# A change to a kernel

A Trainium2 kernel in Tile. Each change is traced through the code before it is run; then its result is given, and at the end why.

## The inputs

From the reference program:

~~~python
D_MODEL = 1024
BATCH = 1
SEQ = 2048
DEPTH = 1
GLA_HEADS = 4
GLA_DK = D_MODEL // 16
GLA_DV = D_MODEL // 8
GLA_WIDTH = GLA_HEADS * GLA_DV
GLA_GATE_RANK = 16
GLA_GATE_TAU = 16.0
GLA_CHUNK = 64
SWA_Q_HEADS = 8
SWA_KV_HEADS = 2
SWA_HEAD_DIM = D_MODEL // 16
SWA_WIDTH = SWA_Q_HEADS * SWA_HEAD_DIM
WINDOW = 128
SWA_BLOCK = 128
ROPE_THETA = 10000.0
RMS_EPS = 1e-6
D_MIX = GLA_WIDTH + SWA_WIDTH
COL_SIZES = (
    GLA_HEADS * GLA_DK,
    GLA_HEADS * GLA_DK,
    GLA_WIDTH,
    GLA_GATE_RANK,
    GLA_WIDTH,
    SWA_WIDTH,
    SWA_KV_HEADS * SWA_HEAD_DIM,
    SWA_KV_HEADS * SWA_HEAD_DIM,
    SWA_WIDTH,
)
D_IN = (4 * GLA_HEADS * GLA_DK // 2) + 2 * GLA_WIDTH + GLA_GATE_RANK + 2 * SWA_WIDTH + 2 * SWA_KV_HEADS * SWA_HEAD_DIM
kernel_name = "hymba_gla_swa_sink_adaln"
_drawn_inputs = setup_inputs
def setup_inputs(seed: int = 0) -> dict:
    key = jax.random.key(seed)
    ks = jax.random.split(key, 16)
    f32 = jnp.float32
    x = jax.random.normal(ks[0], (BATCH, SEQ, D_MODEL), f32)
    c = jax.random.normal(ks[1], (BATCH, D_MODEL), f32)
    offsets = jax.random.randint(ks[2], (BATCH, 1), 0, 4096, dtype=jnp.int32)
    positions = jnp.arange(SEQ, dtype=jnp.int32)[None, :] + offsets
    w_ada = jax.random.normal(ks[3], (DEPTH, D_MODEL, 3 * D_MODEL), f32) * (0.5 * D_MODEL ** -0.5)
    gate_bias = jnp.concatenate([jnp.zeros((2 * D_MODEL,), f32), jnp.ones((D_MODEL,), f32)])
    b_ada = gate_bias[None, :] + 0.02 * jax.random.normal(ks[4], (DEPTH, 3 * D_MODEL), f32)
    g_norm = 1.0 + 0.02 * jax.random.normal(ks[5], (DEPTH, D_MODEL), f32)
    w_in = jax.random.normal(ks[6], (DEPTH, D_MODEL, D_IN), f32) * (D_MODEL ** -0.5)
    w_decay = jax.random.normal(ks[7], (DEPTH, GLA_GATE_RANK, GLA_HEADS * GLA_DK), f32) * (GLA_GATE_RANK ** -0.5)
    b_decay = 0.1 * jax.random.normal(ks[8], (DEPTH, GLA_HEADS * GLA_DK), f32)
    g_gla_head = 1.0 + 0.02 * jax.random.normal(ks[9], (DEPTH, GLA_WIDTH), f32)
    sinks = 0.5 * jax.random.normal(ks[10], (DEPTH, SWA_Q_HEADS), f32)
    w_out = jax.random.normal(ks[11], (DEPTH, D_MIX, D_MODEL), f32) * (D_MIX ** -0.5)
    g_final = 1.0 + 0.02 * jax.random.normal(ks[12], (D_MODEL,), f32)
    return {"x": x, "c": c, "positions": positions, "w_ada": w_ada, "b_ada": b_ada,
            "g_norm": g_norm, "w_in": w_in, "w_decay": w_decay, "b_decay": b_decay,
            "g_gla_head": g_gla_head, "sinks": sinks, "w_out": w_out, "g_final": g_final}
def setup_inputs(seed=0):
    import zlib
    import numpy as np
    out = dict(_drawn_inputs(seed))
    spreads = {}
    factors = {'g_norm': 2.837, 'b_decay': 2.716, 'g_gla_head': 21.148, 'sinks': 64.0, 'g_final': 8.244}
    for name, (base, spread) in spreads.items():
        noise = np.random.default_rng([zlib.crc32(name.encode()), seed]).standard_normal(out[name].shape)
        drawn = base * np.exp(spread * noise) if base else spread * noise
        out[name] = __import__('jax').numpy.asarray(drawn.astype(out[name].dtype))
    for name, factor in factors.items():
        out[name] = (out[name] * factor).astype(out[name].dtype)
    return out
~~~

## The kernel

This version passes the check below. Parts that the changes do not touch are left out, as marked.

~~~python
from contextlib import ExitStack
import concourse.bass as bass
import concourse.tile as tile
from concourse import mybir
from concourse._compat import with_exitstack
from concourse.masks import make_identity
F32 = mybir.dt.float32
F32R = mybir.dt.float32r
I32 = mybir.dt.int32
AF = mybir.ActivationFunctionType
ALU = mybir.AluOpType
AX = mybir.AxisListType
PSUM = bass.MemoryType.PSUM
DRAM = bass.MemoryType.DRAM
P = 128
D = 1024
S = 2048
KT = D // P
NB = 512
NU = S // NB
TPU = NB // P
EPS = 1e-6
TAU = 16.0
GQ, GK, GV, GA, GZ, SQ, SK, SV, SZ = 0, 256, 512, 1024, 1040, 1552, 2064, 2192, 2320
SLOTS = [
# ... lines 26 to 34 left out
    ("sq1", ((SQ + 256, 256),)),
    ("sz1", ((SZ + 256, 256),)),
]
SLOT_N = {n: sum(w for _, w in ps) for n, ps in SLOTS}
SLOT_O = {}
# ... lines 40 to 43 left out
W_COLS = _o
MAXN = 272
HB, ZS, VB, GB, QR = 14, 5, 9, 6, 8
INV_2PI = 0.15915494309189535
MAGIC = 12582912.0
COARSE = 65536.0
PI_C = (6.28125, 0.0019350051879882812, 3.019813448190689e-07, 1.0253376273028358e-11)
PI_F = (6.28125, 0.001934051513671875, 1.255422830581665e-06, 2.430840251310684e-10)
PI_MAX = 3.1415925
@with_exitstack
def layer_kernel(ctx, tc, x, xT, w_ada, w_gate, b_cols, b_gate, g_cols, c_cols, pos, inv_freq,
                 w_in, w_dec, g_head, sinks, w_out, g_fin, out):
    nc = tc.nc
    V, A, G, T, SY = nc.vector, nc.scalar, nc.gpsimd, nc.tensor, nc.sync
    def pool(name, bufs, space=None):
        kw = {} if space is None else {"space": space}
        return ctx.enter_context(tc.tile_pool(name=name, bufs=bufs, **kw))
    ctx2 = ExitStack()
    const = pool("const", 1)
    hp = pool("hp", HB)
    wp = pool("wp", 2)
    stp = pool("stp", 4)
    mm = pool("mm", 2, PSUM)
    att = pool("att", 1, PSUM)
    dram = pool("dram", 1, DRAM)
    mixd = dram.tile([P, 8, S], F32, name="mixd")
    def f(ap):
        return ap.bitcast(F32)
    def chain(prev, cur):
        if prev is not None:
            tc.add_manual_dep(
                cur.ins if hasattr(cur, "ins") else cur,
                (prev.ins if hasattr(prev, "ins") else prev).name,
                mybir.DependencyInfo(mybir.DependencyClass.NoSync, mybir.DependencyReason.DATA),
                reason="bank order",
            )
        return cur
    ident = const.tile([P, P], F32, name="ident")
    make_identity(nc, ident)
    ones = const.tile([P, P], F32, name="ones")
    G.memset(ones, 1.0)
    eps_c = const.tile([P, 1], F32, name="eps_c")
    G.memset(eps_c, EPS)
    up_ex = const.tile([P, P], F32, name="up_ex")
    G.affine_select(up_ex, ones, pattern=[[1, P]], base=-1, channel_multiplier=-1,
                    compare_op=ALU.is_ge, fill=0.0)
    m_ex = up_ex.bitcast(I32)
    c_sb = const.tile([P, KT], F32, name="c_sb")
    SY.dma_start(c_sb, c_cols)
    b_sb = const.tile([P, KT, 2], F32, name="b_sb")
    SY.dma_start(b_sb, b_cols)
    g_sb = const.tile([P, KT], F32, name="g_sb")
    SY.dma_start(g_sb, g_cols)
    def load_small():
        gh = const.tile([P, 4], F32, name="gh")
        A.dma_start(gh, g_head)
        sk = const.tile([P, 8], F32, name="sk")
        A.dma_start(sk, sinks.broadcast_to([P, 8]))
        nsk = const.tile([P, 8], F32, name="nsk")
        V.tensor_scalar(nsk, sk, -1.0, None, op0=ALU.mult)
        wd = const.tile([17, 256], F32, name="wd")
        A.dma_start(wd, w_dec)
        return gh, sk, nsk, wd
    def rope_tables(tmp):
        cos = const.tile([P, 16, 32], F32, name="cos")
        sin = const.tile([P, 16, 32], F32, name="sin")
        pi_t = tmp.tile([P, 16], I32, name="pos_i", tag="posi", bufs=1)
        A.dma_start(pi_t, pos)
        fr = tmp.tile([P, 32], F32, name="fr", tag="fr", bufs=1)
        A.dma_start(fr, inv_freq.broadcast_to([P, 32]))
        pf = tmp.tile([P, 16], F32, name="pos_f", tag="posf", bufs=1)
        V.tensor_copy(pf, pi_t)
        n = tmp.tile([P, NB], F32, name="rn", tag="rn", bufs=1)
        r = tmp.tile([P, NB], F32, name="rr", tag="rr", bufs=1)
        l = sin.rearrange("p a b -> p (a b)")
        V.tensor_tensor(r.rearrange("p (a b) -> p a b", a=16),
                        pf.unsqueeze(2).broadcast_to([P, 16, 32]),
                        fr.unsqueeze(1).broadcast_to([P, 16, 32]), ALU.mult)
        V.tensor_scalar(n, r, INV_2PI / COARSE, MAGIC, op0=ALU.mult, op1=ALU.add)
        V.tensor_scalar(n, n, MAGIC, COARSE, op0=ALU.subtract, op1=ALU.mult)
        V.scalar_tensor_tensor(r, n, -PI_C[0], r, op0=ALU.mult, op1=ALU.add)
        V.scalar_tensor_tensor(r, n, -PI_C[1], r, op0=ALU.mult, op1=ALU.add)
        V.tensor_scalar(l, n, PI_C[2], None, op0=ALU.mult)
        V.scalar_tensor_tensor(l, n, PI_C[3], l, op0=ALU.mult, op1=ALU.add)
        V.tensor_scalar(n, r, INV_2PI, MAGIC, op0=ALU.mult, op1=ALU.add)
        V.tensor_scalar(n, n, MAGIC, None, op0=ALU.subtract)
        for p_ in PI_F:
            V.scalar_tensor_tensor(r, n, -p_, r, op0=ALU.mult, op1=ALU.add)
        V.tensor_tensor(r, r, l, ALU.subtract)
        V.tensor_scalar(n, r, INV_2PI, MAGIC, op0=ALU.mult, op1=ALU.add)
        V.tensor_scalar(n, n, MAGIC, None, op0=ALU.subtract)
        for p_ in PI_F:
            V.scalar_tensor_tensor(r, n, -p_, r, op0=ALU.mult, op1=ALU.add)
        V.tensor_scalar(r, r, PI_MAX, -PI_MAX, op0=ALU.min, op1=ALU.max)
        first = A.activation(l, r, AF.Sin)
        last0 = first
        cf = cos.rearrange("p a b -> p (a b)")
        last = A.activation(cf, r, AF.Sin, scale=0.5)
        V.tensor_tensor(cf, cf, cf, ALU.mult)
        V.tensor_scalar(cf, cf, -2.0, 1.0, op0=ALU.mult, op1=ALU.add)
        table = chain(last, A.preload_act_table_set("natural_log_exp_and_others"))
        chain(last0, table)
        return cos, sin, table
    begin = ctx2.enter_context(tc.tile_pool(name="begin2", bufs=1))
    cos, sin, table = rope_tables(begin)
    s_c = const.tile([P, KT], F32, name="s_c")
    chain(table, A.activation(s_c, c_sb, AF.Exp, scale=-1.0))
    V.tensor_scalar(s_c, s_c, 1.0, None, op0=ALU.add)
    V.reciprocal(s_c, s_c)
    V.tensor_tensor(s_c, s_c, c_sb, ALU.mult)
    amul = const.tile([P, KT], F32, name="amul")
    ashift = const.tile([P, KT], F32, name="ashift")
    def ada_cols(j):
        wa = begin.tile([P, KT, 2, P], F32, name=f"wa{j}", tag="wa", bufs=2)
        SY.dma_start(wa, w_ada[:, j])
        acc = begin.tile([P, 2, P], F32, name=f"acc{j}", tag="acc", bufs=2)
        V.tensor_scalar(acc, wa[:, 0], s_c[:, 0:1], None, op0=ALU.mult)
        for k in range(1, KT):
            V.scalar_tensor_tensor(acc, wa[:, k], s_c[:, k:k + 1], acc, op0=ALU.mult, op1=ALU.add)
        pm = att.tile([P, NB], F32, name=f"pm{j}", tag="px" if j % 2 else "pqk")
        for i in range(2):
            T.matmul(pm[:, i:i + 1], acc[:, i], ones[:, 0:1], start=True, stop=True)
        V.tensor_tensor(ashift[:, j:j + 1], pm[:, 0:1], b_sb[:, j, 0:1], ALU.add)
        t1 = begin.tile([P, 1], F32, name=f"adt{j}", tag="adt", bufs=2)
        V.tensor_tensor(t1, pm[:, 1:2], b_sb[:, j, 1:2], ALU.add)
        V.tensor_scalar(amul[:, j:j + 1], t1, 1.0, g_sb[:, j:j + 1], op0=ALU.add, op1=ALU.mult)
    def late_rows():
        acc = [keep.tile([P, NB], F32, name=f"gate{i}", tag="qk0", bufs=2) for i in range(2)]
        gfs = [keep.tile([P, NB], F32, name=f"gf{i}", tag="qk1", bufs=2) for i in range(2)]
        for i in range(2):
            sl = slice(i * NB, (i + 1) * NB)
            A.dma_start(gfs[i], g_fin[:, sl].broadcast_to([P, NB]))
        for i in range(2):
            sl = slice(i * NB, (i + 1) * NB)
            for k in range(KT):
                wg = stp.tile([P, NB], F32, name=f"wg{i}{k}", tag="st")
                A.dma_start(wg, w_gate[:, k, sl])
                if k == 0:
                    V.tensor_scalar(acc[i], wg, s_c[:, 0:1], None, op0=ALU.mult)
                else:
                    V.scalar_tensor_tensor(acc[i], wg, s_c[:, k:k + 1], acc[i],
                                           op0=ALU.mult, op1=ALU.add)
            bg = stp.tile([P, NB], F32, name=f"bg{i}", tag="st")
            A.dma_start(bg, b_gate[:, sl].broadcast_to([P, NB]))
            pg = att.tile([P, NB], F32, name=f"pg{i}", tag="px")
            T.matmul(pg, ones, acc[i], start=True, stop=True)
            V.tensor_tensor(acc[i], pg, bg, ALU.add)
        return acc, gfs
    def load_w(u, name, by_k=False):
        n = SLOT_N[name]
        o = SLOT_O[name]
        hi = wp.tile([P, KT, MAXN], F32R, name=f"wh_{name}{u}", tag="wh")
        lo = wp.tile([P, KT, MAXN], F32R, name=f"wl_{name}{u}", tag="wl")
        src = w_in[:, o:o + KT * n].rearrange("p (k n) -> p k n", n=n)
        step = 1 if by_k else 2
        def part(k):
            e = min(k + step, KT)
            raw = stp.tile([P, 2, MAXN], F32, name=f"wr_{name}{u}{k}", tag="st")
            r_ = raw[:, :e - k, :n]
            SY.dma_start(r_, src[:, k:e])
            A.copy(hi[:, k:e, :n], r_)
            V.tensor_tensor(lo[:, k:e, :n], r_, f(hi[:, k:e, :n]), ALU.subtract)
        if by_k:
            return hi, lo, part
        for k in range(0, KT, step):
            part(k)
        return hi, lo
    def mm3(ps, lh, ll, rh, rl, first, last):
        T.matmul(ps, lh, rh, start=first, stop=False)
        T.matmul(ps, lh, rl, start=False, stop=False)
        T.matmul(ps, ll, rh, start=False, stop=last)
    hh = [None] * KT
    hl = [None] * KT
    rstd = [None, None]
    xt0 = []
    def h_tiles(u):
        for j in range(KT):
            hh[j] = hp.tile([P, NB], F32R, name=f"hh{u}_{j}", tag="hh")
            hl[j] = hp.tile([P, NB], F32R, name=f"hl{u}_{j}", tag="hl")
    def h_split(j, xt, th, tl):
        A.activation(xt, xt, AF.Identity, bias=ashift[:, j:j + 1], scale=amul[:, j:j + 1])
        V.tensor_copy(th, xt)
        V.tensor_tensor(tl, xt, f(th), ALU.subtract)
    def rsqrt(r, ms):
        t = tmp.tile(list(r.shape), F32, name="nwt", tag=f"nwt{r.shape[1]}")
        A.activation(r, ms, AF.Ln)
        A.activation(r, r, AF.Exp, scale=-0.5)
        V.tensor_tensor(t, r, r, ALU.mult)
        V.tensor_tensor(t, t, ms, ALU.mult)
        V.tensor_scalar(t, t, -0.5, 1.5, op0=ALU.mult, op1=ALU.add)
        V.tensor_tensor(r, r, t, ALU.mult)
    def norm0_start():
        ps = att.tile([P, NB], F32, name="ss", tag="ppt")
        for j in range(KT):
            xt = begin.tile([P, NB], F32, name=f"xt0_{j}", tag="xt0", bufs=KT)
            (SY if j % 2 == 0 else A).dma_start(xt, xT[j * P:(j + 1) * P, 0:NB])
            xt0.append(xt)
            sq = begin.tile([P, NB], F32, name=f"sq{j}", tag="sq", bufs=3)
            A.activation(sq, xt, AF.Square)
            T.matmul(ps, ones, sq, start=(j == 0), stop=(j == KT - 1))
        r = begin.tile([P, NB], F32, name="rstd0", tag="rstd", bufs=1)
        A.activation(r, ps, AF.Ln, bias=eps_c, scale=1.0 / D)
        A.activation(r, r, AF.Exp, scale=-0.5)
        rstd[0] = r
    def norm0_k(j):
        xt = xt0[j]
        G.tensor_tensor(xt, xt, rstd[0], ALU.mult)
        hh[j] = hp.tile([P, NB], F32R, name=f"hh0_{j}", tag="hh")
        hl[j] = hp.tile([P, NB], F32R, name=f"hl0_{j}", tag="hl")
        h_split(j, xt, hh[j], hl[j])
    def norm(u):
        sq = tmp.tile([P, TPU, 2], F32, name="sq1", tag="sq1", bufs=1)
        for t in range(TPU):
            for i in range(2):
                xn = stp.tile([P, NB], F32, name=f"xn{t}{i}", tag="xs", bufs=2)
                SY.dma_start(xn, x[u * NB + t * P:u * NB + (t + 1) * P, i * NB:(i + 1) * NB])
                A.activation(xn, xn, AF.Square, accum_out=sq[:, t, i:i + 1])
        ss = tmp.tile([P, TPU], F32, name="ss1", tag="ss1", bufs=1)
        rr = tmp.tile([P, TPU], F32, name="rr1", tag="rr1", bufs=1)
        V.tensor_tensor(ss, sq[:, :, 0], sq[:, :, 1], ALU.add)
        V.tensor_scalar(ss, ss, 1.0 / D, EPS, op0=ALU.mult, op1=ALU.add)
        rsqrt(rr, ss)
        r = keep.tile([P, NB], F32, name="rstd1", tag="r1")
        pr = att.tile([P, NB], F32, name="pr", tag="px")
        for t in range(TPU):
            dg = tmp.tile([P, P], F32, name=f"dg{t}", tag="dg", bufs=1)
            V.tensor_scalar(dg, ident, rr[:, t:t + 1], None, op0=ALU.mult)
            T.matmul(pr[:, t * P:(t + 1) * P], ones, dg, start=True, stop=True)
        A.copy(r, pr)
        nh, nl = [], []
        for j in range(KT):
            nh.append(hp.tile([P, NB], F32R, name=f"hh{u}_{j}", tag="hh"))
            nl.append(hp.tile([P, NB], F32R, name=f"hl{u}_{j}", tag="hl"))
            xt = stp.tile([P, NB], F32, name=f"xt1_{j}", tag="xs", bufs=2)
            SY.dma_start(xt, xT[j * P:(j + 1) * P, u * NB:(u + 1) * NB])
            G.tensor_tensor(xt, xt, r, ALU.mult)
            h_split(j, xt, nh[j], nl[j])
        return nh, nl
    def log_sigmoid(z, e):
        V.scalar_tensor_tensor(e, z, -1.0, z, op0=ALU.mult, op1=ALU.min)
        A.activation(e, e, AF.Exp)
        A.activation(e, e, AF.Ln, bias=1.0)
        V.scalar_tensor_tensor(e, z, 0.0, e, op0=ALU.min, op1=ALU.subtract)
    def gate_evac(ps, z, g=None):
        A.copy(z, ps)
        e = tmp.tile([P, NB], F32, name="ge", tag="ge", bufs=1)
        log_sigmoid(z, e)
        A.activation(e, e, AF.Exp)
        if g is None:
            G.tensor_tensor(z, z, e, ALU.mult)
        else:
            V.scalar_tensor_tensor(z, z, g, e, op0=ALU.mult, op1=ALU.mult)
    def rope(dst, src, nh, t):
        r2 = tmp.tile([P, nh, 64], F32, name="rope2", tag="rope2")
        V.tensor_tensor(dst.rearrange("p h (a b) -> p (h a) b", a=2),
                        src.rearrange("p h (a b) -> p (h a) b", a=2),
                        cos[:, t].unsqueeze(1).broadcast_to([P, 2 * nh, 32]), ALU.mult)
        V.scalar_tensor_tensor(r2[:, :, 0:32], src[:, :, 32:64], -1.0,
                               sin[:, t].unsqueeze(1).broadcast_to([P, nh, 32]), op0=ALU.mult, op1=ALU.mult)
        V.tensor_tensor(r2[:, :, 32:64], src[:, :, 0:32],
                        sin[:, t].unsqueeze(1).broadcast_to([P, nh, 32]), ALU.mult)
        G.tensor_tensor(dst, dst, r2, ALU.add)
    def proj_t(w, sink):
        wh, wl = w
        for ct in range(2):
            cs = slice(ct * P, (ct + 1) * P)
            p = mm.tile([P, NB], F32, name=f"pt{ct}", tag="mm")
            for k in range(KT):
                mm3(p, wh[:, k, cs], wl[:, k, cs], hh[k], hl[k], k == 0, k == KT - 1)
            sink(ct, p)
    def proj_t_outer(ws, each):
        ps = []
        for i, w in enumerate(ws):
            for ct in range(2):
                ps.append((mm if i == 0 else att).tile([P, NB], F32, name=f"po{i}{ct}",
                                                       tag="mm" if i == 0 else "psc", bufs=2))
        for k in range(KT):
            each(k)
            for i, w in enumerate(ws):
                for ct in range(2):
                    cs = slice(ct * P, (ct + 1) * P)
                    mm3(ps[2 * i + ct], w[0][:, k, cs], w[1][:, k, cs], hh[k], hl[k], k == 0, k == KT - 1)
        return ps
    def proj_n(w, n, sink):
        wh, wl = w
        for t in range(TPU):
            ts = slice(t * P, (t + 1) * P)
            p = mm.tile([P, NB], F32, name=f"pn{t}", tag="mm")
            for k in range(KT):
                mm3(p[:, :n], hh[k][:, ts], hl[k][:, ts], wh[:, k, :n], wl[:, k, :n], k == 0, k == KT - 1)
            sink(t, p)
# ... lines 335 to 340 left out
    def sink_qk(pair):
        def sink(ct, ps):
            t = keep.tile([P, NB], F32, name=f"qk{ct}", tag=f"qk{ct}", bufs=2)
            A.activation(t, ps, AF.Copy, scale=0.125 if ct == 0 else 1.0)
            qk[pair, ct] = t
        return sink
    def sink_gz(pair):
        def sink(ct, ps):
            z = keep.tile([P, NB], F32, name="zs", tag="zs", bufs=ZS)
            h = 2 * pair + ct
            gate_evac(ps, z, gh[:, h:h + 1])
            gzs[pair, ct] = z
        return sink
    def sink_gv(pair):
        def sink(t, ps):
            v = keep.tile([P, 256], F32, name="v", tag="gv", bufs=GB)
            A.copy(v, ps[:, 0:256])
            gv[pair, t] = v
            if pair == 0:
                if t == 0:
                    gat[1] = tmp.tile([P, TPU, 32], F32, name="ga", tag="ga")
                    G.memset(gat[1][:, :, 16:17], 1.0)
                V.tensor_copy(gat[1][:, t, 0:16], ps[:, 256:272])
        return sink
    def gla(u, pair):
        q, k = qk[pair, 0], qk[pair, 1]
        if pair == 0:
            gat[0] = keep.tile([17, NB], F32, name="gat", tag="gat", bufs=1)
            pt = att.tile([P, NB], F32, name="gaT", tag="pqk")
# ... lines 370 to 372 left out
        pz = att.tile([P, NB], F32, name="pz", tag="pqk")
        T.matmul(pz, wd[:, pair * P:(pair + 1) * P], gat[0], start=True, stop=True)
        z = tmp.tile([P, NB], F32, name="dz", tag="t_d")
        A.copy(z, pz)
        e = tmp.tile([P, NB], F32, name="de", tag="t_a")
        log_sigmoid(z, e)
        bc = tmp.tile([P, 4, P], F32, name="bc", tag="t_d")
        for i in range(4):
            V.tensor_tensor_scan(bc[:, i], ones, e[:, i * P:(i + 1) * P], 0.0, ALU.mult, ALU.add)
        ebm = tmp.tile([P, 4], F32, name="ebm", tag="ebm")
        A.activation(ebm, bc[:, :, 63], AF.Exp, scale=1.0 / TAU)
        d = tmp.tile([P, 4, P], F32, name="dd", tag="t_e", bufs=1)
        V.tensor_tensor(d, bc, bc[:, :, 63:64].broadcast_to([P, 4, P]), ALU.subtract)
        ep = tmp.tile([P, 4, P], F32, name="ep", tag="t_b")
        A.activation(ep, d, AF.Exp, scale=1.0 / TAU)
        en = tmp.tile([P, 4, P], F32, name="en", tag="t_f")
        A.activation(en, d, AF.Exp, scale=-1.0 / TAU)
# ... lines 390 to 393 left out
        elast = tmp.tile([P, 4], F32, name="elast", tag="elast", bufs=3)
        V.tensor_copy(elast, ep[:, :, 127])
        pk = att.tile([P, NB], F32, name="pk", tag="ppt")
        for i in range(4):
            T.transpose(pk[:, i * P:(i + 1) * P], k3[:, i], ident)
        kn = tmp.tile([P, 4, P], F32, name="kn", tag="t_c")
        A.copy(kn, pk.rearrange("p (a b) -> p a b", a=4))
        pc = [att.tile([P, 4, P], F32, name=f"pc{h}", tag="psc", bufs=2) for h in range(2)]
# ... lines 402 to 406 left out
        for h in range(2):
            s_ = tmp.tile([P, 4, P], F32, name="sT", tag="t_d")
# ... lines 409 to 413 left out
        pu4 = att.tile([P, 4, P], F32, name="pu", tag="px")
        for i in range(4):
# ... lines 416 to 420 left out
            if state[pair] is None:
                rs.append(None)
                qn = keep.tile([P, P], F32, name=f"Q{pair}", tag=f"Q{pair}", bufs=2)
                V.tensor_copy(qn, pu)
            else:
                r = keep.tile([P, P], F32, name=f"R{pair}", tag="R", bufs=5)
                V.tensor_scalar(r, state[pair], e127[pair], ebm[:, i:i + 1], op0=ALU.mult, op1=ALU.mult)
                rs.append(r)
                qn = keep.tile([P, P], F32, name=f"Q{pair}", tag=f"Q{pair}", bufs=2)
# ... lines 430 to 432 left out
        for h in range(2):
            hs = slice(h * 64, h * 64 + 64)
            po = att.tile([P, NB], F32, name="po", tag="ppo")
# ... lines 436 to 444 left out
            sq = tmp.tile([P, NB], F32, name="osq", tag="t_f")
            A.activation(sq, po, AF.Square)
            pm = att.tile([P, NB], F32, name="pms", tag="pqk")
            T.matmul(pm, ones, sq, start=True, stop=True)
            rt = tmp.tile([P, NB], F32, name="ort", tag="t_e", bufs=1)
            A.activation(rt, pm, AF.Ln, bias=eps_c, scale=1.0 / 128)
            A.activation(rt, rt, AF.Exp, scale=-0.5)
            ms = tmp.tile([P, NB], F32, name="oms", tag="t_b")
# ... lines 453 to 458 left out
    def sink_kv(u):
        def sink(t, ps):
            tt = u * TPU + t
            kt = keep.tile([P, 2, 64], F32, name="kr", tag="kr", bufs=VB)
            rope(kt, ps[:, 0:128].rearrange("p (h d) -> p h d", h=2), 2, tt)
            kr[tt] = kt
            v = keep.tile([P, 2, 2, 64], F32R, name="vs", tag="v", bufs=VB)
            pv = ps[:, 128:256].rearrange("p (h d) -> p h d", h=2)
            A.copy(v[:, :, 0], pv)
            V.tensor_tensor(v[:, :, 1], pv, f(v[:, :, 0]), ALU.subtract)
            vs[tt] = v
        return sink
    def sink_sz(kv):
        def sink(ct, ps):
            z = keep.tile([P, NB], F32, name="zs", tag="zs", bufs=ZS)
            gate_evac(ps, z)
            szs[kv, ct] = z
        return sink
    kst = []
    def make_kst():
        for i in range(2):
            kst.append(keep.tile([P, 5 * P], F32R, name=f"kst{i}"))
    def key_tile(kv, tt, slot):
        kh, kl = kst
        kd = tmp.tile([P, 2, 64], F32, name="kd", tag="kd")
        G.tensor_copy(kd, kr[tt][:, kv:kv + 1].broadcast_to([P, 2, 64]))
        pk = att.tile([P, NB], F32, name="pkt", tag="pqk")
        T.transpose(pk[:, 0:P], kd.rearrange("p a b -> p (a b)"), ident)
        ks = slice(slot * P, (slot + 1) * P)
        A.copy(kh[:, ks], pk[:, 0:P])
        V.tensor_tensor(kl[:, ks], pk[:, 0:P], f(kh[:, ks]), ALU.subtract)
    def sink_sq(u, kv, qr_of):
        def sink(t, ps):
            q = keep.tile([P, 4, 64], F32, name="qr", tag="qr", bufs=QR)
            rope(q, ps[:, 0:256].rearrange("p (h d) -> p h d", h=4), 4, u * TPU + t)
            qr_of[t] = q
        return sink
    def swa_tile(u, kv, t, q):
        tt = u * TPU + t
        first = tt == 0
        key_tile(kv, tt, t + 1)
        kh, kl = kst
        pq = att.tile([P, 2, P], F32, name="pq", tag="pqk")
        for pr in range(2):
            T.transpose(pq[:, pr], q[:, 2 * pr:2 * pr + 2].rearrange("p a b -> p (a b)"), ident)
        qs = tmp.tile([P, 4, P], F32R, name="qs", tag="t_f")
        lo, hi = slice(0, 64), slice(64, 128)
# ... lines 506 to 508 left out
        s = tmp.tile([P, 4, P], F32, name="s", tag="t_a")
        j0 = t * P if not first else P
        nj = 2 * P if not first else P
        for pr in range(2):
            ps = att.tile([P, 2, 2 * P], F32, name="psc", tag="psc", bufs=2)
# ... lines 514 to 526 left out
        mx = tmp.tile([P, 4], F32, name="mx", tag="mx")
        V.tensor_reduce(mx, s, AX.X, ALU.max)
        hs = slice(4 * kv, 4 * kv + 4)
        nm = tmp.tile([P, 4], F32, name="nm", tag="nm")
        V.scalar_tensor_tensor(nm, mx, -0.125, nsk[:, hs], op0=ALU.mult, op1=ALU.min)
        es = tmp.tile([P, 4], F32, name="es", tag="es")
        V.tensor_tensor(es, sk[:, hs], nm, ALU.add)
        A.activation(es, es, AF.Exp)
        den = tmp.tile([P, 4], F32, name="den", tag="den")
# ... lines 536 to 541 left out
        pt = att.tile([P, 4, P], F32, name="ppt", tag="ppt")
# ... lines 543 to 545 left out
        h_ = tmp.tile([P, 4, P], F32R, name="ph", tag="t_b")
        A.copy(h_, pt)
        l_ = tmp.tile([P, 4, P], F32R, name="pl", tag="t_c")
        V.tensor_tensor(l_, pt, f(h_), ALU.subtract)
        for i, src in enumerate((h_, l_)):
            if not first:
                pv = tmp.tile([P, 4, P], F32R, name=f"pp{i}", tag="t_d" if i == 0 else "t_e", bufs=2 - i)
# ... lines 553 to 558 left out
        po = att.tile([P, 4, P], F32, name="ppo", tag="ppo")
# ... lines 560 to 562 left out
        o = tmp.tile([P, 2, P], F32, name="o", tag="o", bufs=3)
        A.copy(o[lo], po[hi, 0::2])
        A.copy(o[hi], po[lo, 1::2])
        V.tensor_tensor(o[lo], po[lo, 0::2], o[lo], ALU.add)
        V.tensor_tensor(o[hi], po[hi, 1::2], o[hi], ALU.add)
        for pr in range(2):
            G.tensor_tensor(o[:, pr], o[:, pr], szs[kv, pr][:, t * P:(t + 1) * P], ALU.mult)
        SY.dma_start(mixd[:, 4 + 2 * kv:6 + 2 * kv, tt * P:(tt + 1) * P], o)
    def swa(u, kv, qr_of):
        for t in range(TPU):
            if u > 0 and t == 0:
                key_tile(kv, u * TPU + t - 1, 0)
            swa_tile(u, kv, t, qr_of[t])
    woh, wol = [], []
    def load_wout():
        for k in range(KT):
            hs, ls = [], []
            for n in range(2):
                ns = slice(n * NB, (n + 1) * NB)
                if k < KT - 1:
                    h_ = hp.tile([P, NB], F32R, name=f"woh{k}{n}", tag="hh")
                    l_ = hp.tile([P, NB], F32R, name=f"wol{k}{n}", tag="hl")
                else:
                    h_ = tmp.tile([P, NB], F32R, name=f"woh{k}{n}", tag="t_c")
                    l_ = tmp.tile([P, NB], F32R, name=f"wol{k}{n}", tag="t_d")
                raw = stp.tile([P, NB], F32, name=f"wor{k}{n}", tag="st")
                SY.dma_start(raw, w_out[k * P:(k + 1) * P, ns])
                A.copy(h_, raw)
                V.tensor_tensor(l_, raw, f(h_), ALU.subtract)
                hs.append(h_)
                ls.append(l_)
            woh.append(hs)
            wol.append(ls)
    def out_tile(t):
        ts = slice(t * P, (t + 1) * P)
        raw = wp.tile([P, KT, P], F32, name=f"mr{t}", tag="wl")
        m2 = wp.tile([P, 2, KT, P], F32R, name=f"m2{t}", tag="wh")
        mh, ml = m2[:, 0], m2[:, 1]
        SY.dma_start(raw, mixd[:, :, ts])
        A.copy(mh, raw)
        V.tensor_tensor(ml, raw, f(mh), ALU.subtract)
        xt, r = [], []
        sq = tmp.tile([P, 2], F32, name="fsq", tag="fsq")
        for n in range(2):
            ns = slice(n * NB, (n + 1) * NB)
            xt.append(keep.tile([P, NB], F32, name=f"xr{t}{n}", tag="zs", bufs=ZS))
            A.dma_start(xt[n], x[ts, ns])
            r.append(tmp.tile([P, NB], F32, name=f"r{t}{n}", tag="t_a" if n == 0 else "t_b"))
        for n in range(2):
            ns = slice(n * NB, (n + 1) * NB)
            p = mm.tile([P, NB], F32, name=f"py{n}", tag="mm")
            for k in range(KT):
                mm3(p, mh[:, k], ml[:, k], woh[k][n], wol[k][n], k == 0, k == KT - 1)
            V.tensor_tensor(r[n], p, gate[n], ALU.mult)
            G.tensor_tensor(r[n], r[n], xt[n], ALU.add)
            A.activation(xt[n], r[n], AF.Square, accum_out=sq[:, n:n + 1])
        ms = tmp.tile([P, 1], F32, name="fms", tag="fms")
        rr = tmp.tile([P, 1], F32, name="frr", tag="frr")
        V.tensor_tensor(ms, sq[:, 0:1], sq[:, 1:2], ALU.add)
        V.tensor_scalar(ms, ms, 1.0 / D, EPS, op0=ALU.mult, op1=ALU.add)
        rsqrt(rr, ms)
        for n in range(2):
            ns = slice(n * NB, (n + 1) * NB)
            V.scalar_tensor_tensor(r[n], r[n], rr, gfin[n], op0=ALU.mult, op1=ALU.mult)
            SY.dma_start(out[ts, ns], r[n])
    norm0_start()
    w0 = load_w(0, "sz0", by_k=True)
    w1 = load_w(0, "sz1", by_k=True)
    def first_k(k):
        ada_cols(k)
        w0[2](k)
        w1[2](k)
        norm0_k(k)
    ps = proj_t_outer([w0, w1], first_k)
    ctx2.close()
    keep = pool("keep", 1)
    tmp = pool("tmp", 2)
    make_kst()
    for i in range(2):
        for ct in range(2):
            sink_sz(i)(ct, ps[2 * i + ct])
    gh, sk, nsk, wd = load_small()
    for u in range(NU):
        qr0, qr1 = {}, {}
        proj_n(load_w(u, "kv"), 256, sink_kv(u))
        proj_n(load_w(u, "sq0"), 256, sink_sq(u, 0, qr0))
        if u > 0:
            proj_t(load_w(u, "sz0"), sink_sz(0))
        swa(u, 0, qr0)
        proj_n(load_w(u, "gv0"), 272, sink_gv(0))
        proj_t(load_w(u, "qk0"), sink_qk(0))
        proj_t(load_w(u, "gz0"), sink_gz(0))
        gla(u, 0)
        proj_n(load_w(u, "sq1"), 256, sink_sq(u, 1, qr1))
        if u > 0:
            proj_t(load_w(u, "sz1"), sink_sz(1))
        if u < NU - 1:
            h_next = norm(u + 1)
        swa(u, 1, qr1)
        proj_n(load_w(u, "gv1"), 256, sink_gv(1))
        proj_t(load_w(u, "qk1"), sink_qk(1))
        proj_t(load_w(u, "gz1"), sink_gz(1))
        gla(u, 1)
        if u < NU - 1:
            hh, hl = h_next
    gate, gfin = late_rows()
    load_wout()
    for t in range(S // P):
        out_tile(t)
_INS = ["x", "xT", "w_ada", "w_gate", "b_cols", "b_gate", "g_cols", "c_cols", "pos", "inv_freq",
        "w_in", "w_dec", "g_head", "sinks", "w_out", "g_fin"]
def kernel(**inputs):
    import numpy as np
# ... lines 676 to 678 left out
    cont = np.ascontiguousarray
    x = cont(a["x"][0])
    wa = a["w_ada"][0]
# ... lines 682 to 684 left out
    for name, cols in SLOTS:
        w = np.concatenate([w_in[:, s:s + n] for s, n in cols], axis=1)
        pieces.append(w.reshape(KT, P, -1).transpose(1, 0, 2).reshape(P, -1))
    arrays = {
        "x": x,
        "xT": cont(x.T),
        "w_ada": cont(wa[:, :2 * D].reshape(KT, P, 2, KT, P).transpose(1, 3, 0, 2, 4)),
        "w_gate": cont(wa[:, 2 * D:].reshape(KT, P, D).transpose(1, 0, 2)),
        "b_cols": cont(ba[:2 * D].reshape(2, KT, P).transpose(2, 1, 0)),
        "b_gate": cont(ba[None, 2 * D:]),
        "g_cols": cont(a["g_norm"][0].reshape(KT, P).T),
        "c_cols": cont(a["c"][0].reshape(KT, P).T),
        "pos": cont(a["positions"][0].reshape(S // P, P).T),
        "inv_freq": (np.float32(1) / (10000.0 ** (np.arange(0, 64, 2) / 64)).astype(np.float32))[None, :],
        "w_in": cont(np.concatenate(pieces, axis=1)),
        "w_dec": cont(np.concatenate([a["w_decay"][0], a["b_decay"]], axis=0)),
        "g_head": cont(a["g_gla_head"][0].reshape(4, P).T),
        "sinks": cont(a["sinks"]),
# ... lines 703 to 707 left out
    for name in _INS:
        v = arrays[name]
        feed[f"in_{name}"] = v
        args.append(nc.dram_tensor(f"in_{name}", v.shape, mybir.dt.from_np(v.dtype), kind="ExternalInput").ap())
    args.append(nc.dram_tensor("out_0", (S, D), F32, kind="ExternalOutput").ap())
# ... lines 713 to 717 left out
~~~

## The check

Each version is built for the chip and then run in the instruction-level simulator with its race detector on. The run must end, and the outputs must be finite and agree with the reference within bounds. A version can fail by a data race, a semaphore race, a deadlock, NaN or inf, wrong values, a read of memory that it has not written, or a refusal by the build. The simulator fills memory that was never written with NaN and refuses most reads of bytes that still belong to an earlier tile. Tile gives a tile its slot at its first write; tiles of one tag take their slots in the order in which the code first writes them, while other ready work may be reordered; a deadlock over slots is found when the kernel is built.

## Change 1, to the kernel above

~~~diff
--- before.py
+++ after.py
@@ -43,7 +43,7 @@
     _o += KT * SLOT_N[_n]
 W_COLS = _o
 MAXN = 272
-HB, ZS, VB, GB, QR = 14, 5, 9, 6, 8
+HB, ZS, VB, GB, QR, WAB = 14, 5, 9, 6, 8, 3
 INV_2PI = 0.15915494309189535
 MAGIC = 12582912.0
 COARSE = 65536.0
@@ -78,6 +78,9 @@
                 reason="bank order",
             )
         return cur
+    A.preload_act_table_set("natural_log_exp_and_others")
+    c_sb = const.tile([P, KT], F32, name="c_sb")
+    SY.dma_start(c_sb, c_cols)
     ident = const.tile([P, P], F32, name="ident")
     make_identity(nc, ident)
     ones = const.tile([P, P], F32, name="ones")
@@ -88,12 +91,8 @@
     G.affine_select(up_ex, ones, pattern=[[1, P]], base=-1, channel_multiplier=-1,
                     compare_op=ALU.is_ge, fill=0.0)
     m_ex = up_ex.bitcast(I32)
-    c_sb = const.tile([P, KT], F32, name="c_sb")
-    SY.dma_start(c_sb, c_cols)
     b_sb = const.tile([P, KT, 2], F32, name="b_sb")
-    SY.dma_start(b_sb, b_cols)
     g_sb = const.tile([P, KT], F32, name="g_sb")
-    SY.dma_start(g_sb, g_cols)
     def load_small():
         gh = const.tile([P, 4], F32, name="gh")
         A.dma_start(gh, g_head)
@@ -104,14 +103,13 @@
         wd = const.tile([17, 256], F32, name="wd")
         A.dma_start(wd, w_dec)
         return gh, sk, nsk, wd
-    def rope_tables(tmp):
-        cos = const.tile([P, 16, 32], F32, name="cos")
-        sin = const.tile([P, 16, 32], F32, name="sin")
+    def rope_angles(tmp):
         pi_t = tmp.tile([P, 16], I32, name="pos_i", tag="posi", bufs=1)
         A.dma_start(pi_t, pos)
         fr = tmp.tile([P, 32], F32, name="fr", tag="fr", bufs=1)
         A.dma_start(fr, inv_freq.broadcast_to([P, 32]))
         pf = tmp.tile([P, 16], F32, name="pos_f", tag="posf", bufs=1)
+        yield
         V.tensor_copy(pf, pi_t)
         n = tmp.tile([P, NB], F32, name="rn", tag="rn", bufs=1)
         r = tmp.tile([P, NB], F32, name="rr", tag="rr", bufs=1)
@@ -135,74 +133,93 @@
         for p_ in PI_F:
             V.scalar_tensor_tensor(r, n, -p_, r, op0=ALU.mult, op1=ALU.add)
         V.tensor_scalar(r, r, PI_MAX, -PI_MAX, op0=ALU.min, op1=ALU.max)
-        first = A.activation(l, r, AF.Sin)
-        last0 = first
+        yield r
+    def rope_tables(r, after):
+        l = sin.rearrange("p a b -> p (a b)")
         cf = cos.rearrange("p a b -> p (a b)")
-        last = A.activation(cf, r, AF.Sin, scale=0.5)
+        sins = [chain(after, A.activation(l, r, AF.Sin)),
+                chain(after, A.activation(cf, r, AF.Sin, scale=0.5))]
         V.tensor_tensor(cf, cf, cf, ALU.mult)
         V.tensor_scalar(cf, cf, -2.0, 1.0, op0=ALU.mult, op1=ALU.add)
-        table = chain(last, A.preload_act_table_set("natural_log_exp_and_others"))
-        chain(last0, table)
-        return cos, sin, table
+        table = A.preload_act_table_set("natural_log_exp_and_others")
+        for i in sins:
+            chain(i, table)
+        return table
     begin = ctx2.enter_context(tc.tile_pool(name="begin2", bufs=1))
-    cos, sin, table = rope_tables(begin)
     s_c = const.tile([P, KT], F32, name="s_c")
-    chain(table, A.activation(s_c, c_sb, AF.Exp, scale=-1.0))
+    A.activation(s_c, c_sb, AF.Exp, scale=-1.0)
     V.tensor_scalar(s_c, s_c, 1.0, None, op0=ALU.add)
     V.reciprocal(s_c, s_c)
     V.tensor_tensor(s_c, s_c, c_sb, ALU.mult)
     amul = const.tile([P, KT], F32, name="amul")
     ashift = const.tile([P, KT], F32, name="ashift")
+    ada = const.tile([P, KT, 2], F32, name="ada")
+    def silu_rows():
+        row = begin.tile([P, D], F32, name="srow")
+        for i in range(2):
+            pb = att.tile([P, 4, P], F32, name=f"pb{i}", tag="ppt" if i == 0 else "ppo")
+            for k in range(4):
+                j = 4 * i + k
+                T.matmul(pb[:, k], s_c[:, j:j + 1].broadcast_to([P, P]), ident, start=True, stop=True)
+            A.copy(row[:, i * NB:(i + 1) * NB], pb.rearrange("p a b -> p (a b)"))
+        return row
+    def ada_load(j):
+        wa = begin.tile([P, 2, D], F32, name=f"wa{j}", tag="wa", bufs=WAB)
+        was[j] = wa
+        wa_dma[0] = SY.dma_start(wa, w_ada[:, j])
+    was = {}
+    wa_dma = [None]
     def ada_cols(j):
-        wa = begin.tile([P, KT, 2, P], F32, name=f"wa{j}", tag="wa", bufs=2)
-        SY.dma_start(wa, w_ada[:, j])
-        acc = begin.tile([P, 2, P], F32, name=f"acc{j}", tag="acc", bufs=2)
-        V.tensor_scalar(acc, wa[:, 0], s_c[:, 0:1], None, op0=ALU.mult)
-        for k in range(1, KT):
-            V.scalar_tensor_tensor(acc, wa[:, k], s_c[:, k:k + 1], acc, op0=ALU.mult, op1=ALU.add)
-        pm = att.tile([P, NB], F32, name=f"pm{j}", tag="px" if j % 2 else "pqk")
+        wa = was.pop(j)
         for i in range(2):
-            T.matmul(pm[:, i:i + 1], acc[:, i], ones[:, 0:1], start=True, stop=True)
-        V.tensor_tensor(ashift[:, j:j + 1], pm[:, 0:1], b_sb[:, j, 0:1], ALU.add)
-        t1 = begin.tile([P, 1], F32, name=f"adt{j}", tag="adt", bufs=2)
-        V.tensor_tensor(t1, pm[:, 1:2], b_sb[:, j, 1:2], ALU.add)
-        V.tensor_scalar(amul[:, j:j + 1], t1, 1.0, g_sb[:, j:j + 1], op0=ALU.add, op1=ALU.mult)
+            V.scalar_tensor_tensor(wa[:, i], wa[:, i], 1.0, srow, op0=ALU.mult, op1=ALU.mult,
+                                   accum_out=ada[:, j, i:i + 1])
+        V.tensor_tensor(ashift[:, j:j + 1], ada[:, j, 0:1], b_sb[:, j, 0:1], ALU.add)
+        V.tensor_tensor(ada[:, j, 1:2], ada[:, j, 1:2], b_sb[:, j, 1:2], ALU.add)
+        V.tensor_scalar(amul[:, j:j + 1], ada[:, j, 1:2], 1.0, g_sb[:, j:j + 1], op0=ALU.add, op1=ALU.mult)
     def late_rows():
-        acc = [keep.tile([P, NB], F32, name=f"gate{i}", tag="qk0", bufs=2) for i in range(2)]
-        gfs = [keep.tile([P, NB], F32, name=f"gf{i}", tag="qk1", bufs=2) for i in range(2)]
+        acc = [keep.tile([P, NB], F32, name=f"gate{i}") for i in range(2)]
+        gfs = [keep.tile([P, NB], F32, name=f"gf{i}", tag="r1" if i else "gf") for i in range(2)]
         for i in range(2):
             sl = slice(i * NB, (i + 1) * NB)
-            A.dma_start(gfs[i], g_fin[:, sl].broadcast_to([P, NB]))
+            SY.dma_start(gfs[i], g_fin[:, sl].broadcast_to([P, NB]))
         for i in range(2):
             sl = slice(i * NB, (i + 1) * NB)
             for k in range(KT):
-                wg = stp.tile([P, NB], F32, name=f"wg{i}{k}", tag="st")
-                A.dma_start(wg, w_gate[:, k, sl])
+                wg = stp.tile([P, NB], F32, name=f"wg{i}{k}", tag="xs", bufs=2)
+                SY.dma_start(wg, w_gate[:, k, sl])
                 if k == 0:
                     V.tensor_scalar(acc[i], wg, s_c[:, 0:1], None, op0=ALU.mult)
                 else:
                     V.scalar_tensor_tensor(acc[i], wg, s_c[:, k:k + 1], acc[i],
                                            op0=ALU.mult, op1=ALU.add)
-            bg = stp.tile([P, NB], F32, name=f"bg{i}", tag="st")
-            A.dma_start(bg, b_gate[:, sl].broadcast_to([P, NB]))
+            bg = stp.tile([P, NB], F32, name=f"bg{i}", tag="xs", bufs=2)
+            SY.dma_start(bg, b_gate[:, sl].broadcast_to([P, NB]))
             pg = att.tile([P, NB], F32, name=f"pg{i}", tag="px")
             T.matmul(pg, ones, acc[i], start=True, stop=True)
             V.tensor_tensor(acc[i], pg, bg, ALU.add)
         return acc, gfs
-    def load_w(u, name, by_k=False):
+    def load_w(u, name, by_k=False, own=False):
         n = SLOT_N[name]
         o = SLOT_O[name]
-        hi = wp.tile([P, KT, MAXN], F32R, name=f"wh_{name}{u}", tag="wh")
-        lo = wp.tile([P, KT, MAXN], F32R, name=f"wl_{name}{u}", tag="wl")
+        if own:
+            hi = begin.tile([P, KT, n], F32R, name=f"wh_{name}{u}")
+            lo = begin.tile([P, KT, n], F32R, name=f"wl_{name}{u}")
+        else:
+            hi = wp.tile([P, KT, MAXN], F32R, name=f"wh_{name}{u}", tag="wh")
+            lo = wp.tile([P, KT, MAXN], F32R, name=f"wl_{name}{u}", tag="wl")
         src = w_in[:, o:o + KT * n].rearrange("p (k n) -> p k n", n=n)
         step = 1 if by_k else 2
         def part(k):
             e = min(k + step, KT)
-            raw = stp.tile([P, 2, MAXN], F32, name=f"wr_{name}{u}{k}", tag="st")
+            if by_k:
+                raw = begin.tile([P, 1, n], F32, name=f"wr_{name}{u}{k}", tag="st0", bufs=8)
+            else:
+                raw = stp.tile([P, 2, MAXN], F32, name=f"wr_{name}{u}{k}", tag="st")
             r_ = raw[:, :e - k, :n]
             SY.dma_start(r_, src[:, k:e])
             A.copy(hi[:, k:e, :n], r_)
-            V.tensor_tensor(lo[:, k:e, :n], r_, f(hi[:, k:e, :n]), ALU.subtract)
+            (G if by_k and not own else V).tensor_tensor(lo[:, k:e, :n], r_, f(hi[:, k:e, :n]), ALU.subtract)
         if by_k:
             return hi, lo, part
         for k in range(0, KT, step):
@@ -220,10 +237,11 @@
         for j in range(KT):
             hh[j] = hp.tile([P, NB], F32R, name=f"hh{u}_{j}", tag="hh")
             hl[j] = hp.tile([P, NB], F32R, name=f"hl{u}_{j}", tag="hl")
-    def h_split(j, xt, th, tl):
-        A.activation(xt, xt, AF.Identity, bias=ashift[:, j:j + 1], scale=amul[:, j:j + 1])
-        V.tensor_copy(th, xt)
+    def h_split(j, xt, th, tl, copy):
+        i = A.activation(xt, xt, AF.Identity, bias=ashift[:, j:j + 1], scale=amul[:, j:j + 1])
+        copy(th, xt)
         V.tensor_tensor(tl, xt, f(th), ALU.subtract)
+        return i
     def rsqrt(r, ms):
         t = tmp.tile(list(r.shape), F32, name="nwt", tag=f"nwt{r.shape[1]}")
         A.activation(r, ms, AF.Ln)
@@ -233,30 +251,34 @@
         V.tensor_scalar(t, t, -0.5, 1.5, op0=ALU.mult, op1=ALU.add)
         V.tensor_tensor(r, r, t, ALU.mult)
     def norm0_start():
-        ps = att.tile([P, NB], F32, name="ss", tag="ppt")
+        ps = att.tile([P, NB], F32, name="ss", tag="px")
+        acc = begin.tile([P, NB], F32, name="ssq")
         for j in range(KT):
             xt = begin.tile([P, NB], F32, name=f"xt0_{j}", tag="xt0", bufs=KT)
-            (SY if j % 2 == 0 else A).dma_start(xt, xT[j * P:(j + 1) * P, 0:NB])
+            SY.dma_start(xt, xT[j * P:(j + 1) * P, 0:NB])
             xt0.append(xt)
-            sq = begin.tile([P, NB], F32, name=f"sq{j}", tag="sq", bufs=3)
+            sq = acc if j == 0 else begin.tile([P, NB], F32, name=f"sq{j}", tag="sq", bufs=3)
             A.activation(sq, xt, AF.Square)
-            T.matmul(ps, ones, sq, start=(j == 0), stop=(j == KT - 1))
+            if j > 0:
+                V.tensor_tensor(acc, acc, sq, ALU.add)
+        T.matmul(ps, ones, acc, start=True, stop=True)
         r = begin.tile([P, NB], F32, name="rstd0", tag="rstd", bufs=1)
         A.activation(r, ps, AF.Ln, bias=eps_c, scale=1.0 / D)
-        A.activation(r, r, AF.Exp, scale=-0.5)
+        last = A.activation(r, r, AF.Exp, scale=-0.5)
         rstd[0] = r
+        return last
     def norm0_k(j):
         xt = xt0[j]
         G.tensor_tensor(xt, xt, rstd[0], ALU.mult)
         hh[j] = hp.tile([P, NB], F32R, name=f"hh0_{j}", tag="hh")
         hl[j] = hp.tile([P, NB], F32R, name=f"hl0_{j}", tag="hl")
-        h_split(j, xt, hh[j], hl[j])
+        return h_split(j, xt, hh[j], hl[j], A.copy)
     def norm(u):
         sq = tmp.tile([P, TPU, 2], F32, name="sq1", tag="sq1", bufs=1)
         for t in range(TPU):
             for i in range(2):
                 xn = stp.tile([P, NB], F32, name=f"xn{t}{i}", tag="xs", bufs=2)
-                SY.dma_start(xn, x[u * NB + t * P:u * NB + (t + 1) * P, i * NB:(i + 1) * NB])
+                chain(wa_dma[0], SY.dma_start(xn, x[u * NB + t * P:u * NB + (t + 1) * P, i * NB:(i + 1) * NB]))
                 A.activation(xn, xn, AF.Square, accum_out=sq[:, t, i:i + 1])
         ss = tmp.tile([P, TPU], F32, name="ss1", tag="ss1", bufs=1)
         rr = tmp.tile([P, TPU], F32, name="rr1", tag="rr1", bufs=1)
@@ -277,7 +299,7 @@
             xt = stp.tile([P, NB], F32, name=f"xt1_{j}", tag="xs", bufs=2)
             SY.dma_start(xt, xT[j * P:(j + 1) * P, u * NB:(u + 1) * NB])
             G.tensor_tensor(xt, xt, r, ALU.mult)
-            h_split(j, xt, nh[j], nl[j])
+            h_split(j, xt, nh[j], nl[j], V.tensor_copy)
         return nh, nl
     def log_sigmoid(z, e):
         V.scalar_tensor_tensor(e, z, -1.0, z, op0=ALU.mult, op1=ALU.min)
@@ -313,10 +335,9 @@
             sink(ct, p)
     def proj_t_outer(ws, each):
         ps = []
-        for i, w in enumerate(ws):
-            for ct in range(2):
-                ps.append((mm if i == 0 else att).tile([P, NB], F32, name=f"po{i}{ct}",
-                                                       tag="mm" if i == 0 else "psc", bufs=2))
+        for tag in ("mm", "mm", "psc", "psc", "ppt", "ppo"):
+            b = 2 if tag in ("mm", "psc") else 1
+            ps.append((mm if tag == "mm" else att).tile([P, NB], F32, name=f"po{len(ps)}", tag=tag, bufs=b))
         for k in range(KT):
             each(k)
             for i, w in enumerate(ws):
@@ -574,8 +595,8 @@
                 key_tile(kv, u * TPU + t - 1, 0)
             swa_tile(u, kv, t, qr_of[t])
     woh, wol = [], []
-    def load_wout():
-        for k in range(KT):
+    def load_wout(ks):
+        for k in ks:
             hs, ls = [], []
             for n in range(2):
                 ns = slice(n * NB, (n + 1) * NB)
@@ -583,9 +604,9 @@
                     h_ = hp.tile([P, NB], F32R, name=f"woh{k}{n}", tag="hh")
                     l_ = hp.tile([P, NB], F32R, name=f"wol{k}{n}", tag="hl")
                 else:
-                    h_ = tmp.tile([P, NB], F32R, name=f"woh{k}{n}", tag="t_c")
-                    l_ = tmp.tile([P, NB], F32R, name=f"wol{k}{n}", tag="t_d")
-                raw = stp.tile([P, NB], F32, name=f"wor{k}{n}", tag="st")
+                    h_ = kst[n][:, 0:NB]
+                    l_ = keep.tile([P, NB], F32R, name=f"wol{k}{n}", tag="zs", bufs=ZS)
+                raw = stp.tile([P, NB], F32, name=f"wor{k}{n}", tag="xs", bufs=2)
                 SY.dma_start(raw, w_out[k * P:(k + 1) * P, ns])
                 A.copy(h_, raw)
                 V.tensor_tensor(l_, raw, f(h_), ALU.subtract)
@@ -625,22 +646,33 @@
             ns = slice(n * NB, (n + 1) * NB)
             V.scalar_tensor_tensor(r[n], r[n], rr, gfin[n], op0=ALU.mult, op1=ALU.mult)
             SY.dma_start(out[ts, ns], r[n])
+    cos = const.tile([P, 16, 32], F32, name="cos")
+    sin = const.tile([P, 16, 32], F32, name="sin")
+    angles = rope_angles(begin)
+    next(angles)
     norm0_start()
-    w0 = load_w(0, "sz0", by_k=True)
-    w1 = load_w(0, "sz1", by_k=True)
+    srow = silu_rows()
+    A.dma_start(b_sb, b_cols)
+    A.dma_start(g_sb, g_cols)
+    wk = [load_w(0, "qk0", by_k=True), load_w(0, "sz0", by_k=True, own=True), load_w(0, "sz1", by_k=True, own=True)]
+    norm0 = []
     def first_k(k):
+        ada_load(k)
+        for w in wk:
+            w[2](k)
         ada_cols(k)
-        w0[2](k)
-        w1[2](k)
-        norm0_k(k)
-    ps = proj_t_outer([w0, w1], first_k)
+        norm0.append(norm0_k(k))
+    ps = proj_t_outer(wk, first_k)
+    rope_tables(next(angles), norm0[2])
     ctx2.close()
     keep = pool("keep", 1)
     tmp = pool("tmp", 2)
     make_kst()
+    for ct in range(2):
+        sink_qk(0)(ct, ps[ct])
     for i in range(2):
         for ct in range(2):
-            sink_sz(i)(ct, ps[2 * i + ct])
+            sink_sz(i)(ct, ps[2 + 2 * i + ct])
     gh, sk, nsk, wd = load_small()
     for u in range(NU):
         qr0, qr1 = {}, {}
@@ -650,7 +682,8 @@
             proj_t(load_w(u, "sz0"), sink_sz(0))
         swa(u, 0, qr0)
         proj_n(load_w(u, "gv0"), 272, sink_gv(0))
-        proj_t(load_w(u, "qk0"), sink_qk(0))
+        if u > 0:
+            proj_t(load_w(u, "qk0"), sink_qk(0))
         proj_t(load_w(u, "gz0"), sink_gz(0))
         gla(u, 0)
         proj_n(load_w(u, "sq1"), 256, sink_sq(u, 1, qr1))
@@ -658,15 +691,18 @@
             proj_t(load_w(u, "sz1"), sink_sz(1))
         if u < NU - 1:
             h_next = norm(u + 1)
+        else:
+            gate, gfin = late_rows()
+            load_wout(range(3))
         swa(u, 1, qr1)
         proj_n(load_w(u, "gv1"), 256, sink_gv(1))
         proj_t(load_w(u, "qk1"), sink_qk(1))
         proj_t(load_w(u, "gz1"), sink_gz(1))
+        if u == NU - 1:
+            load_wout(range(3, KT))
         gla(u, 1)
         if u < NU - 1:
             hh, hl = h_next
-    gate, gfin = late_rows()
-    load_wout()
     for t in range(S // P):
         out_tile(t)
 _INS = ["x", "xT", "w_ada", "w_gate", "b_cols", "b_gate", "g_cols", "c_cols", "pos", "inv_freq",
@@ -688,7 +724,7 @@
     arrays = {
         "x": x,
         "xT": cont(x.T),
-        "w_ada": cont(wa[:, :2 * D].reshape(KT, P, 2, KT, P).transpose(1, 3, 0, 2, 4)),
+        "w_ada": cont(wa[:, :2 * D].reshape(D, 2, KT, P).transpose(3, 2, 1, 0)),
         "w_gate": cont(wa[:, 2 * D:].reshape(KT, P, D).transpose(1, 0, 2)),
         "b_cols": cont(ba[:2 * D].reshape(2, KT, P).transpose(2, 1, 0)),
         "b_gate": cont(ba[None, 2 * D:]),
~~~

### Trace

1. Hunks in order.
 - `WAB = 3` is a new constant.
 - A preload is added at the top, and `c_sb` with its DMA moves up. The `b_sb` and `g_sb` DMAs move to the A queue, later.
 - `rope_tables` splits into the generator `rope_angles` plus `rope_tables(r, after)`.
 - `s_c` loses its chain. `ada` and `silu_rows` (PSUM tags `ppt`, `ppo`) are new; `ada_load` is split off; `ada_cols` becomes a row product with `accum_out`.
 - `late_rows` uses new keep tiles (`gate0`, `gate1`, `gf`, `r1`) and tag `xs`.
 - `load_w` gains `own`, `st0` and a G subtract.
 - `h_split` takes `copy`. `norm0_start` sums on V and uses `px`. `norm` chains its loads.
 - `proj_t_outer` takes three weights on six banks.
 - `load_wout(ks)` puts its last k in `kst` and `zs`.
 - The main order changes: `qk0` is projected first, and late work moves into u = 3.
 - The host layout of `w_ada` changes.

2. `w_ada` layout. `reshape(D, 2, KT, P).transpose(3, 2, 1, 0)` has element [p, j, i, d] = wa[d, 1024i + 128j + p]. `w_ada[:, j]` is [128, 2, 1024], which matches `wa`. The sum over d with silu(c)[d] gives shift (i=0) or scale (i=1) for feature 128j + p, which is the column of `ashift[:, j]` and `b_sb[:, j, i]`. For j = 7, p = 127, i = 1 the column is 2047, the last one kept.

3. `silu_rows`. `T.matmul(pb[:, k], s_c[:, j:j + 1].broadcast_to([P, P]), ident, ...)` gives out[m, n] = sum over p of s_c[p, j]·ident[p, n] = s_c[n, j] for every m. With j = 4i + k, `row[:, 128j + n]` = silu(c[128j + n]), because `c_cols` is `reshape(KT, P).T`. Could four `start=True` matmuls in one bank destroy each other? The Trainium skill's PSUM page says `first_mm` clears bits and leaves data, and none of these accumulates. The stationary step of zero is an ordinary element step on fp32. The A copy reads the whole written bank.

4. `ada_cols`. `scalar_tensor_tensor(wa[:, i], wa[:, i], 1.0, srow, mult, mult, accum_out=ada[:, j, i:i + 1])` has all operands in SBUF, fp32, 1024 wide, with output and input identical. If the accumulator adds the products, the value is right. The Trainium skill speaks of accumulator outputs on V but does not give this instruction's reduction. If it folded with op1 the values would be wrong; that remains a small doubt. `ada` is written before its readers, and Tile orders them. `b_sb` and `g_sb` get their A DMAs before the first `first_k`.

5. Rope generator. The first `next` issues the two loads and stops at the bare `yield`. The second `next` runs the V arithmetic and yields `r`. `sin` is assigned before either call. `l` holds the low correction until `V.tensor_tensor(r, r, l, ALU.subtract)`, then Sin overwrites it. `norm0[2]` exists because `first_k` has appended eight entries, each an Identity returned by `h_split`. Does the chain make a cycle? Identity(2) → both Sins → preload is forward only, and nothing in k = 3..7 needs `cos`. An Exp slipping among the Sins would cost a table load; the skill says a load is placed before each activation that needs one.

6. PSUM in the first phase. mm has 2 banks; att has px, pqk, psc×2, ppt, ppo: 8 in all. `ss` takes px; `pb0`/`pb1` take ppt and ppo and are freed by the copies into `srow`. `po0..5` then take mm, mm, psc, psc, ppt, ppo. `ps[2 * i + ct]` with i = 0..2 is in range: `ps[0..1]` is qk0, `ps[2 + 2 * i + ct]` is sz0 and sz1. The first matmul into ppt waits on the copy, whose inputs are `s_c` and `ident`, so no loop forms.

7. Rotation at k = 0, 3, 7. `wa` has 3 slots, so `wa3` waits for `ada_cols(0)`, already issued. `st0` has 8 slots and 3 uses per k; use 8 (k = 2) waits until an earlier use has had its copy and subtract. `ada_load(k)` and the weight loads sit ahead of nothing their slots depend on. Would `wh_sz0` and `wh_sz1` share a tag, both being bound to `hi`? Both are read through k = 7, so sharing in a one-buffer pool would hold `wh_sz1` back until the last read of `wh_sz0`. The passing `kst.append(keep.tile(..., name=f"kst{i}"))`, with two live tiles in a one-buffer pool and no tag, shows that the given name separates them. `gate0`/`gate1` follow suit.

8. Space, first phase, bytes per partition.
 - const: 1536 (three squares) + 4096 (cos, sin) + 1024 (wd) + 416 (small tiles at 32 or 64) = 7072.
 - hp: 28·2048 = 57344. wp: 4·8704 = 34816. stp: 8704 + 4096 = 12800. Subtotal 112032.
 - begin: 256 (posi, fr, posf) + 4096 (rn, rr) + 4096 (srow) + 2048 (ssq) + 16384 (xt0) + 6144 (sq) + 2048 (rstd) + 24576 (wa) + 32768 (own weights) + 8192 (st0) = 100608.
 - Total 212640 against about 212,800: about 200 bytes spare. It fits on this count.

9. Space, second phase. Keep grows by gate0, gate1 and gf, 6144. Visible keep is 66560 and visible tmp about 33.2 KB, near 211.8 KB with the 112032. Parts of `gla` and `swa_tile` are left out, so an exact total cannot be formed; visible tiles fit.

10. `load_wout(range(3))` at u = 3. hh holds 8 live tiles of 14; k = 0..2 × 2 = 6 fills it exactly. `range(3, KT)` comes after gz1, the last reader of the eight: k = 3..6 needs 8 and 8 are free. k = 7 writes `kst[n][:, 0:NB]`, 512 of 640 columns, after the `swa(3, 1)` reads, ordered as a write after reads on the same tile. `wol7*` takes 2 of 5 zs slots beside two `gzs[1]`; szs is finished. `out_tile` needs two `xr` slots: one is free and two more return when `gla(3, 1)` ends, which waits on none of this.

11. `late_rows`. `r1` is free at u = 3 since `norm(3)` ended; `xs` rotates through 2 slots, each released by V or the copy. `pg` uses px after `gla(3, 0)`. `s_c` still holds silu. `gate` and `gfin` are bound before `out_tile`.

12. Remaining places. `acc` starts as the j = 0 square and receives seven adds before one `ones` matmul: the same sum. `sink_qk(0)` fills `qk[0, ct]` with u = 0 data and the u = 0 projection is skipped, so each pair is written once; tag bufs 2 covers both pairs. The G subtract reads and writes SBUF only, which suits GpSimd. `chain(wa_dma[0], ...)` points backwards on SY.

13. Weighing. No failing line was found. The riskiest new accesses are the space margin of about 200 bytes, closed by the sum in step 8, and the `accum_out` sum, left to the instruction's ordinary meaning. The forecast is that the version passes, with H and then F as residual risks.

Verdict before the run: it passes the check (chance of passing: 80 in 100).

### Result

The version passed the check.

## Why change 1 passed

A near version was refused by the build:

~~~text
ValueError: I-224: Engine Pool is invalid for TensorScalarPtr instruction. Must be DVE. A scalar_tensor_tensor runs only on the Vector engine (DVE), and the compiler refuses the program. Use nc.vector.scalar_tensor_tensor
  line 652, in layer_kernel: ps = proj_t_outer(wk, first_k)
  line 333, in proj_t_outer: each(k)
  line 650, in first_k: ada_cols(k)
  line 173, in ada_cols: E.scalar_tensor_tensor(wa[:, i], wa[:, i], 1.0, srow, op0=ALU.mult, op1=ALU.mult,
~~~

From that version to this one (the hunks that bear on the fault; 13 others are left out):

~~~diff
--- before.py
+++ after.py
@@ -170,6 +172,6 @@
     def ada_cols(j):
         wa = was.pop(j)
-        for i, E in enumerate((G, V)):
-            E.scalar_tensor_tensor(wa[:, i], wa[:, i], 1.0, srow, op0=ALU.mult, op1=ALU.mult,
+        for i in range(2):
+            V.scalar_tensor_tensor(wa[:, i], wa[:, i], 1.0, srow, op0=ALU.mult, op1=ALU.mult,
                                    accum_out=ada[:, j, i:i + 1])
         V.tensor_tensor(ashift[:, j:j + 1], ada[:, j, 0:1], b_sb[:, j, 0:1], ALU.add)
~~~

The place where the near version broke is `ada_cols`, where each half of `wa` is reduced against `srow` by `scalar_tensor_tensor` with `accum_out`. The passing version issues both as `V.scalar_tensor_tensor(wa[:, i], wa[:, i], 1.0, srow, ...)` inside `for i in range(2):`.

The near version wrote `for i, E in enumerate((G, V)):` and `E.scalar_tensor_tensor(...)`, so i = 0 went to Pool. Its run stopped in the build at that line with I-224: Pool is invalid for TensorScalarPtr, and a `scalar_tensor_tensor` runs only on DVE. That rule comes from the message. Other hunks differ as well, but the message's call chain ends at this line, and the replaced loop removes exactly what it rejects.

Pool work that remains in the change is `tensor_tensor`, as in `(G if by_k and not own else V).tensor_tensor(lo[:, k:e, :n], ...)`. The kernel before the change already issued `G.tensor_tensor` and kept its printed `scalar_tensor_tensor` calls on V.

The sum is also right: `w_ada` is laid out as [p, j, i, d], and `srow` carries silu(c)[d] on every partition. The pass confirms that `accum_out` adds the products in the simulator. Space in the first phase is tight but fits: 212640 of about 212,800 bytes.

On a chip. No chip run of this version is shown, and a pass in the simulator leaves that open.

The trace in hindsight. Step 4 decided most: it established shapes, memory and data for the new V instruction, though it never asked which engines accept `scalar_tensor_tensor`, the point on which the near version fell. Its doubt about what `accum_out` sums was a guess, and the simulator pass settles it there. Step 8's sum recounts to 112032 + 100608 = 212640, and the build confirms that it fits. Step 9 could not count the left-out lines; its visible tiles come to 66560 in keep and about 33 KB in tmp. Step 10's slot counts, 8 live plus 6 and then 8 more, hold. No second fault was named.

To carry over. When a change spreads an elementwise instruction over two engines, check that each engine accepts that instruction: here `scalar_tensor_tensor` is accepted on the Vector engine only, while `tensor_tensor` also ran on Pool.
